# Trunk with gated convolution, state-space, cross-attention and feed-forward stages

A Trainium2 kernel in Tile, and a series of changes to it. Each change is traced through the code, then its result is given.

Weights stream in as pieces, each split on ScalarE and VectorE into a high and a low part, and TensorE forms three products per tile in PSUM. Every half piece is one slot and ends in `pump`, which first runs deferred calls and then steps background generators (`ssm`, `conv`, `gelu`) that issue their instructions between those of the matmuls. A generator steps while its credit, its wait slot and the shared `spare` allow it; a positive yield is charged as cost, a negative one is a wait in slots. `mix` spreads `ssm` at slot 24, `conv` at slot 48 and `gelu` at slot 176, drains `conv` at slot 176, and drains `ssm` and then `gelu` at slot 192. The results of `ssm` travel to `gelu` through the DRAM tile `yd`, and dependencies and slot releases follow the order in which the code issues the instructions.

## The inputs

The reference program's inputs, by name, type and shape:

~~~text
x: float32 [1, 256, 2048]
mem: float32 [1, 256, 2048]
mix_norm_g: float32 [1, 2048]
w_in: float32 [1, 2048, 7168]
conv_dw_w: float32 [1, 31, 1024]
conv_dw_b: float32 [1, 1024]
conv_ln_g: float32 [1, 1024]
conv_ln_b: float32 [1, 1024]
conv_w_pw: float32 [1, 1024, 2048]
ssm_a_re: float32 [1, 64, 64]
ssm_a_im: float32 [1, 64, 64]
ssm_log_dt: float32 [1, 64]
ssm_b_re: float32 [1, 64, 64, 16]
ssm_b_im: float32 [1, 64, 64, 16]
ssm_c_re: float32 [1, 64, 16, 64]
ssm_c_im: float32 [1, 64, 16, 64]
ssm_d: float32 [1, 1024]
ssm_w_glu: float32 [1, 1024, 4096]
w_out: float32 [1, 2048, 2048]
xa_norm_g: float32 [1, 2048]
mem_norm_g: float32 [1, 2048]
xa_w_q: float32 [1, 2048, 2048]
xa_w_kv: float32 [1, 2048, 4096]
xa_w_o: float32 [1, 2048, 2048]
ffn_norm_g: float32 [1, 2048]
ffn_w_up: float32 [1, 2048, 11264]
ffn_dw_w: float32 [1, 3, 11264]
ffn_w_down: float32 [1, 5632, 2048]
final_norm_g: float32 [2048]
~~~

## The kernel

This version passes the check below. Parts that the changes do not touch are left out, as marked.

~~~python
import math
from contextlib import ExitStack
import concourse.bass as bass
import concourse.tile as tile
from concourse import mybir
from concourse._compat import with_exitstack
F32 = mybir.dt.float32
F32R = mybir.dt.float32r
AF = mybir.ActivationFunctionType
ALU = mybir.AluOpType
AX = mybir.AxisListType
PSUM = bass.MemoryType.PSUM
DRAM = bass.MemoryType.DRAM
D = 2048
T = 256
EPS = 1e-6
MAGIC = 12582912.0
TWO_PI = 6.2831850
C1 = 6.28125
C2 = 0.0019353071795864769
PAIRS = (range(0, 6), range(6, 11))
XSCALE = 1.0 / math.sqrt(512.0)
PC = {}
_o = 0
for _n, _w in (("mix_g", 16), ("xa_g", 16), ("mem_g", 16), ("ffn_g", 16), ("fin_g", 16),
               ("cdw", 248), ("cdb", 8), ("lng", 8), ("lnb", 8), ("sd", 8),
               ("a_re", 32), ("a_im", 32), ("ldt", 32), ("fdw", 264)):
    PC[_n] = (_o, _o + _w)
    _o += _w
PCOLS = _o
CCOLS = 128 + 128 + 64
class Body:
    AHEAD = 2
    RAW = 3
    ROOM = 1.5
    def __init__(self, ctx, tc, i, out):
        self.ctx, self.tc, self.i, self.out = ctx, tc, i, out
        nc = self.nc = tc.nc
        self.const = ctx.enter_context(tc.tile_pool(name="const", bufs=1))
        self.wp = ctx.enter_context(tc.tile_pool(name="wp", bufs=1))
        self.xa = ctx.enter_context(tc.tile_pool(name="xa", bufs=1))
        self.sp = ctx.enter_context(tc.tile_pool(name="sp", bufs=1))
        self.mmp = ctx.enter_context(tc.tile_pool(name="mmp", bufs=2, space=PSUM))
        self.axp = ctx.enter_context(tc.tile_pool(name="axp", bufs=4, space=PSUM))
        self.dp = ctx.enter_context(tc.tile_pool(name="dp", bufs=1, space=DRAM))
        self.bg, self.later = [], []
        self.slot = self.loaded = self.prepped = 0
        self.raws, self.split = {}, {}
        self.spare = 0.0
        self.n = 0
        self.plan = self.order()
    def order(self):
        o = []
        def g(w, blocks, kqs):
            o.extend((w, nb, kq) for nb in blocks for kq in kqs)
        k4, k2 = range(4), range(2)
        g("w_in", (4, 5, 2, 0, 3, 1, *range(6, 14)), k4)
        g("xa_w_kv", range(8), k4)
        g("conv_w_pw", range(4), k2)
        for b in range(4):
            g("ssm_w_glu", (4 + b, b), k2)
        g("w_out", range(4), k4)
        g("xa_w_q", range(4), k4)
        g("xa_w_o", (0, 1), range(3))
        g("xa_w_o", (0, 1), (3,))
        g("xa_w_o", (2, 3), k4)
        for pairs in PAIRS:
            for q in pairs:
                g("ffn_w_up", (q, 11 + q), k4)
            g("ffn_w_down", range(4), pairs)
        return o
    def nm(self, s):
        self.n += 1
        return f"{s}_{self.n}"
    def st(self, shape=(128, 4, 256), dt=F32, tag="st", bufs=3):
        return self.sp.tile(list(shape), dt, tag=tag, name=self.nm(tag), bufs=bufs)
    def xc(self):
        return self.st(tag="xc", bufs=2)
    def aux(self):
        return self.axp.tile([128, 512], F32, tag="aux", name=self.nm("aux"))
    def par(self, name, j=0, n=1):
        a = PC[name][0] + j
        return self.prm[:, a:a + n]
    def setup(self):
        nc = self.nc
        self.cst = self.const.tile([128, CCOLS], F32, name="cst")
        self.prm = self.const.tile([128, PCOLS], F32, name="prm")
        self.col = self.const.tile([128, 4], F32, name="col")
        self.ident = self.cst[:, 0:128]
        self.ones = self.cst[:, 128:256]
        self.tv = self.cst[:, 256:320]
        nc.vector.memset(self.col[:, 0:1], EPS)
        nc.vector.memset(self.col[:, 1:2], math.pi / 2)
        self.epsc = self.col[:, 0:1]
        self.hpic = self.col[:, 1:2]
        nc.scalar.activation(self.col[:, 2:3], self.col[:, 0:1], AF.Tanh)
    def defer(self, k, fn, us=0.0):
        self.later.append((self.slot + k, us, fn))
    def spread(self, gen, cost, until):
        self.bg.append([gen, cost, until, 0.0, 0])
        return gen
    def step(self, b):
        try:
            c = next(b[0])
            if c < 0:
                b[4] = self.slot - c
                return 0.0
            b[1] -= c
            b[3] -= c
            return c
        except StopIteration:
            self.bg.remove(b)
            return 0.0
    def pump(self):
        self.spare = min(self.spare, 0.0) + self.ROOM
        for x in [x for x in self.later if x[0] <= self.slot]:
            self.later.remove(x)
            self.spare -= x[1]
            x[2]()
        for b in list(self.bg):
            b[3] += max(b[1], 0.5) / max(1, b[2] - self.slot)
        for b in list(self.bg):
            while b in self.bg and b[3] > 0 and b[4] <= self.slot and self.spare > 0:
                self.spare -= self.step(b)
        self.slot += 1
    def drain(self, g):
        for b in list(self.bg):
            if b[0] is g:
                while b in self.bg:
                    self.step(b)
    def load(self, n):
        while self.loaded < min(n, len(self.plan)):
            w, nb, kq = self.plan[self.loaded]
            raw = self.wp.tile([128, 4, 512], F32, tag="raw", name=self.nm("raw"), bufs=self.RAW)
            if self.loaded == 0:
                for h in range(2):
                    self.nc.sync.dma_start(out=raw[:, 2 * h:2 * h + 2, :], in_=self.i[w][nb, kq][:, 2 * h:2 * h + 2, :])
            else:
                self.nc.sync.dma_start(out=raw, in_=self.i[w][nb, kq])
            self.raws[self.loaded] = raw
            self.loaded += 1
    def prep(self, upto):
        nc = self.nc
        while self.prepped <= upto and self.prepped < 2 * len(self.plan):
            s = self.prepped
            i, h = divmod(s, 2)
            if h == 0:
                self.load(i + self.RAW)
            hi, lo = (self.wp.tile([128, 2, 512], F32R, tag=t, name=self.nm(t), bufs=self.AHEAD + 1) for t in ("hi", "lo"))
            src = self.raws[i][:, 2 * h:2 * h + 2, :]
            nc.scalar.copy(hi, src)
            nc.vector.tensor_sub(lo, src, hi.bitcast(F32))
            self.split[s] = hi, lo
            if h == 1:
                del self.raws[i]
            self.prepped += 1
    def piece(self, w, nb, kq):
        for h in range(2):
            assert self.plan[self.slot // 2] == (w, nb, kq) and self.slot % 2 == h
            self.prep(self.slot + self.AHEAD)
            hi, lo = self.split.pop(self.slot)
            for k in range(2):
                yield 2 * h + k, hi[:, k, :], lo[:, k, :]
            self.pump()
    def mm_piece(self, ps, w, nb, kq, xh, xl, first, last):
        nc = self.nc
        for kt, wh, wl in self.piece(w, nb, kq):
            for ct in range(4):
                o = ps[:, ct // 2, (ct % 2) * 256:(ct % 2) * 256 + 256]
                c = slice(ct * 128, ct * 128 + 128)
                st = first and kt == 0 and ct % 2 == 0
                nc.tensor.matmul(o, wh[:, c], xh[:, kt, :], start=st, stop=False, skip_group_check=True)
                nc.tensor.matmul(o, wh[:, c], xl[:, kt, :], start=False, stop=False, skip_group_check=True)
            for ct in range(4):
                o = ps[:, ct // 2, (ct % 2) * 256:(ct % 2) * 256 + 256]
                c = slice(ct * 128, ct * 128 + 128)
                nc.tensor.matmul(o, wl[:, c], xh[:, kt, :], start=False, stop=last and kt == 3, skip_group_check=True)
    def mm_tile(self):
        return self.mmp.tile([128, 2, 512], F32, tag="mm", name=self.nm("mm"))
    def gemm(self, w, nb, xs, kqs=None, after=None):
        ps = self.mm_tile()
        kqs = list(range(len(xs))) if kqs is None else kqs
        for n, kq in enumerate(kqs):
            self.mm_piece(ps, w, nb, kq, xs[n][0], xs[n][1], n == 0, n == len(kqs) - 1)
            if after is not None:
                after(n)
        return ps.rearrange("p a (b t) -> p (a b) t", b=2)
    def gemm_tok(self, w, nb, xs):
        nc = self.nc
        ps = self.mm_tile()
        for n, (xh, xl) in enumerate(xs):
            for kt, wh, wl in self.piece(w, nb, n):
                for mt in range(2):
                    m = slice(mt * 128, mt * 128 + 128)
# ... lines 195 to 201 left out
    def split_tiles(self, pool, tag, c, bufs=1):
        return tuple(pool.tile([128, 4, 256], F32R, tag=f"{tag}{x}{c}", name=self.nm(tag + x), bufs=bufs)
                     for x in "hl")
    def norm_split(self, src, gname, c, hi, lo):
        nc = self.nc
        for j in range(4):
            nc.scalar.activation(hi[:, j, :], src[:, j, :], AF.Copy, scale=self.par(gname, 4 * c + j))
        for j in range(4):
            nc.vector.scalar_tensor_tensor(out=lo[:, j, :], in0=src[:, j, :], scalar=self.par(gname, 4 * c + j),
                                           in1=hi[:, j, :].bitcast(F32), op0=ALU.mult, op1=ALU.subtract)
        self.spare -= 1.6
    def plain_split(self, src, hi, lo):
        self.nc.scalar.copy(hi, src)
        self.nc.vector.tensor_sub(lo, src, hi.bitcast(F32))
        self.spare -= 1.1
    def sq_acc(self, src, acc, first):
        nc = self.nc
        if first:
            nc.scalar.activation(acc, src, AF.Square)
        else:
            sq = self.st()
            nc.scalar.activation(sq, src, AF.Square)
            self.defer(1, lambda: nc.vector.tensor_add(acc, acc, sq), 1.1)
    def acc_tile(self):
        return self.sp.tile([128, 4, 256], F32, tag="acc", name=self.nm("acc"), bufs=1)
    def rs_tile(self):
        return self.sp.tile([128, 256], F32, tag="rs", name=self.nm("rs"), bufs=3)
    def fold(self, acc):
        nc = self.nc
        nc.vector.tensor_add(acc[:, 0:2, :], acc[:, 0:2, :], acc[:, 2:4, :])
        nc.vector.tensor_add(acc[:, 0, :], acc[:, 0, :], acc[:, 1, :])
        return acc[:, 0, :]
    def colsum(self, s):
        ps = self.aux()
        self.nc.tensor.matmul(ps[:, 0:256], self.ones, s, start=True, stop=True)
        return ps[:, 0:256]
    def root(self, ps, n, rs):
        nc = self.nc
        sd = self.rs_tile()
        nc.scalar.activation(sd, ps, AF.Sqrt, scale=1.0 / n, bias=self.epsc)
        nc.vector.reciprocal(rs, sd)
    def rs_later(self, acc, n, at):
        rs = self.rs_tile()
        box = []
        self.defer(at[0], lambda: self.fold(acc), 1.0)
        self.defer(at[1], lambda: box.append(self.colsum(acc[:, 0, :])))
        self.defer(at[2], lambda: self.root(box[0], n, rs), 1.7)
        return rs
    def bc4(self, rs):
        return rs.unsqueeze(1).to_broadcast([128, 4, 256])
    def scaled(self, out, ps, rs):
        self.nc.vector.tensor_tensor(out=out, in0=ps, in1=self.bc4(rs), op=ALU.mult)
        self.spare -= 1.2
    def store(self, dst, src, k=1):
        self.defer(k, lambda: self.nc.sync.dma_start(out=dst, in_=src))
    def ssm_prep(self, P):
        nc, par = self.nc, self.par
        v = nc.vector
        W = P.tile([128, 32, 32], F32, tag="co", name="ssw", bufs=1)
        k = [0]
        def new():
            k[0] += 1
            return W[:, k[0] - 1, :]
        def new4():
            k[0] += 4
            return W[:, k[0] - 4:k[0], :]
# ... lines 268 to 280 left out
        fk = P.tile([128, 4, 32], F32, name="fk")
        mg = P.tile([128, 4, 32], F32, name="mg")
# ... lines 283 to 325 left out
        self.apr, self.api, self.apn = (P.tile([128, 32, 3], F32, name=x) for x in ("apr", "api", "apn"))
        self.zpr, self.zpi = (P.tile([128, 32, 5], F32, name=x) for x in ("zpr", "zpi"))
# ... lines 328 to 343 left out
    def ssm_tiles(self, P):
        nc = self.nc
        self.bp = P.tile([128, 2, 4, 4, 32], F32, name="bp")
        self.ca = [P.tile([128, 2, 4, 5, 32], F32, name=f"ca{x}") for x in range(2)]
        self.tp = [P.tile([128, 4, 4, 32], F32, name=f"tp{x}") for x in range(2)]
        self.xx = P.tile([128, 2, 4, 64], F32, name="xx")
        self.rr = P.tile([128, 4, 64], F32, name="rr")
        for t in [self.bp, self.xx, self.rr] + self.ca + self.tp:
            nc.gpsimd.memset(t, 0.0)
    def ssm(self, P):
# ... lines 354 to 357 left out
        def load(b):
            raws[b] = P.tile([128, 4, 4, 16], F32, tag="bcraw", name=self.nm("bcraw"), bufs=2)
            nc.sync.dma_start(out=raws[b], in_=self.i["bc"][b])
        def prod(b, pw, x, n):
            m = P.tile([128, 4, 5, 16], F32, tag="cm", name=self.nm("cm"), bufs=2)
            o = m[:, :, 0:n, :]
            v.tensor_tensor(out=o, in0=pw[:, 4 * b:4 * b + 4, :].unsqueeze(3).to_broadcast([128, 4, n, 16]),
                            in1=x.unsqueeze(2).to_broadcast([128, 4, n, 16]), op=ALU.mult)
            return o
        def put(dst, x, y, f):
            for g in range(2):
                h = slice(64 * g, 64 * g + 64)
                f(dst[h, :, :, 16 * g:16 * g + 16], x[h], y[h])
        def setup_b(b):
            br, bi = raws[b][:, 0], raws[b][:, 1]
            for g in range(2):
                h = slice(64 * g, 64 * g + 64)
                nc.scalar.copy(self.bp[h, 0, :, 3, 16 * g:16 * g + 16], br[h])
                nc.scalar.mul(self.bp[h, 1, :, 3, 16 * g:16 * g + 16], bi[h], -1.0)
            put(self.bp[:, 0, :, 0:3], prod(b, self.apr, br, 3), prod(b, self.api, bi, 3), v.tensor_sub)
            yield 1.1
            put(self.bp[:, 1, :, 0:3], prod(b, self.apn, br, 3), prod(b, self.apr, bi, 3), v.tensor_sub)
            yield 1.1
        def setup_c(b):
            cr, ci = raws[b][:, 2], raws[b][:, 3]
            ca = self.ca[b % 2]
            x, y = prod(b, self.zpr, cr, 5), prod(b, self.zpi, ci, 5)
            yield 0.8
            put(ca[:, 0], x, y, v.tensor_sub)
            yield 0.8
            x, y = prod(b, self.zpr, ci, 5), prod(b, self.zpi, cr, 5)
            yield 0.8
            put(ca[:, 1], x, y, v.tensor_add)
            yield 0.8
        def turn_b(b):
            ps = [self.aux() for _ in range(2)]
            for ri in range(2):
                for p in range(4):
                    nc.tensor.transpose(ps[ri][:, p * 128:p * 128 + 128], self.bp[:, ri, p].rearrange("p i c -> p (i c)"), self.ident)
            yield -1
            bt[b] = P.tile([128, 2, 4, 128], F32, tag="bt", name=self.nm("bt"), bufs=1)
            for ri in range(2):
                nc.scalar.copy(bt[b][:, ri], ps[ri].rearrange("p (q s) -> p q s", q=4))
        def direct(b):
            ca, tp = self.ca[b % 2], self.tp[b % 2]
            ps = self.aux()
            for p in range(4):
                for ri in range(2):
                    nc.tensor.matmul(ps[:, p * 32:p * 32 + 32], self.bp[:, ri, p].rearrange("p i c -> p (i c)"),
                                     ca[:, ri, p, 0, :], start=ri == 0, stop=ri == 1)
            yield -1
            gs = P.tile([128, 4, 32], F32, tag="gs", name=self.nm("gs"), bufs=2)
            nc.scalar.copy(gs, ps[:, 0:128].rearrange("p (q c) -> p q c", q=4))
            yield -1
            for j in range(4):
                nc.sync.dma_start(out=tp[0:32 * (j + 1), :, j, :], in_=gs[32 * (3 - j):128, :, :])
        load(0)
        load(1)
        yield -3
        yield from setup_b(0)
        yield from setup_c(0)
        yield -1
        yield from turn_b(0)
        yield from direct(0)
        for b in range(8):
            p4 = slice(4 * b, 4 * b + 4)
            nxt = b + 1 < 8
            ph, rd = (P.tile(B4, F32, tag=t, name=self.nm(t), bufs=1) for t in ("ph", "rd"))
            sn, cs = (P.tile(B4, F32, tag=t, name=self.nm(t), bufs=1) for t in ("tsn", "tcs"))
            v.tensor_tensor(out=ph, in0=self.tv.unsqueeze(1).to_broadcast(B4),
                            in1=self.f4[:, p4].unsqueeze(2).to_broadcast(B4), op=ALU.mult)
            v.tensor_scalar(rd, ph, MAGIC, MAGIC, ALU.add, ALU.subtract)
            v.tensor_sub(ph, ph, rd)
            yield 0.9
            if nxt:
                yield from setup_b(b + 1)
            nc.scalar.activation(sn, ph, AF.Sin, scale=TWO_PI)
            nc.scalar.activation(rd, ph, AF.Abs)
            nc.scalar.activation(cs, rd, AF.Sin, scale=-TWO_PI, bias=self.hpic)
            nc.scalar.copy(self.rr[:, :, 1:64], self.r4[:, p4].unsqueeze(2).to_broadcast([128, 4, 63]))
            bu = self.aux()
            for ri in range(2):
                for p in range(4):
                    o = ri * 256 + p * 64
                    nc.tensor.matmul(bu[:, o:o + 64], bt[b][:, ri, p, :], self.up[:, 4 * b + p, :], start=True, stop=True)
            yield -2
            bu2 = bu.rearrange("p (r t) -> p r t", r=2)
            csb = cs.rearrange("p q t -> p (q t)").unsqueeze(1).to_broadcast([128, 2, 256])
            snb = sn.rearrange("p q t -> p (q t)").unsqueeze(1).to_broadcast([128, 2, 256])
            t1, t2, bb, ww = (P.tile([128, 2, 256], F32, tag=t, name=self.nm(t), bufs=1) for t in ("t1", "t2", "bb", "ww"))
            v.tensor_mul(t1, bu2, csb)
            v.tensor_mul(t2, bu2, snb)
            yield 1.3
            v.tensor_sub(bb[:, 0], t1[:, 0], t2[:, 1])
            v.tensor_add(bb[:, 1], t1[:, 1], t2[:, 0])
            yield 0.7
            rf = self.rr.rearrange("p q t -> p (q t)")
            for ri in range(2):
                v.tensor_tensor_scan(ww[:, ri], rf, bb[:, ri], 0.0, ALU.mult, ALU.add)
            yield 1.2
            if nxt:
                yield from turn_b(b + 1)
            v.tensor_mul(t1, ww, csb)
            v.tensor_mul(t2, ww, snb)
            yield 1.2
            q4 = lambda x: x.rearrange("p (q t) -> p q t", q=4)[:, :, 0:63]
            v.tensor_add(self.xx[:, 0, :, 1:64], q4(t1[:, 0]), q4(t2[:, 1]))
            v.tensor_sub(self.xx[:, 1, :, 1:64], q4(t1[:, 1]), q4(t2[:, 0]))
            yield 0.7
            if nxt:
                yield from setup_c(b + 1)
            else:
                yield -1
            ca, tp = self.ca[b % 2], self.tp[b % 2]
            yps = self.aux()
            for p in range(4):
                o = yps[:, p * 64:p * 64 + 64]
                nc.tensor.matmul(o, tp[:, p].rearrange("p j c -> p (j c)"), self.up[:, 4 * b + p, :], start=True, stop=False)
                for ri in range(2):
                    nc.tensor.matmul(o, ca[:, ri, p, 1:5, :].rearrange("p j c -> p (j c)"), self.xx[:, ri, p, :], start=False, stop=ri == 1)
            yield -1
            ys = P.tile(B4, F32, tag="ys", name=self.nm("ys"), bufs=2)
            nc.scalar.copy(ys, yps[:, 0:256].rearrange("p (q t) -> p q t", q=4))
            yield -1
            for j in range(4):
                nc.sync.dma_start(out=self.yd[b, :, j, :].rearrange("(q c) t -> c q t", q=4), in_=ys[32 * j:32 * j + 32])
            if nxt:
                yield from direct(b + 1)
                if b + 2 < 8:
                    load(b + 2)
    def gelu(self, P):
        nc = self.nc
        gh = P.tile([128, 8, 256], F32R, tag="h", name="gh", bufs=1)
        gl = P.tile([128, 8, 256], F32R, tag="co", name="gl", bufs=1)
        self.gs = [(gh[:, 4 * c:4 * c + 4, :], gl[:, 4 * c:4 * c + 4, :]) for c in range(2)]
        for c in range(2):
            u, y = self.xc(), self.xc()
            nc.sync.dma_start(out=u, in_=self.ud[512 * c:512 * c + 512].rearrange("(k p) i t -> p k (i t)", p=128))
            nc.sync.dma_start(out=y, in_=self.yd[4 * c:4 * c + 4].rearrange("k p i t -> p k (i t)"))
            yield -2
            for k in range(4):
                nc.vector.scalar_tensor_tensor(out=y[:, k, :], in0=u[:, k, :], scalar=self.par("sd", 4 * c + k), in1=y[:, k, :],
                                               op0=ALU.mult, op1=ALU.add)
            yield 1.6
            for k in range(4):
                nc.scalar.activation(u[:, k, :].rearrange("p (t i) -> p i t", i=4),
                                     y[:, k, :].rearrange("p (i t) -> p i t", i=4), AF.Gelu_apprx_tanh)
            nc.scalar.copy(self.gs[c][0], u)
            yield -1
            nc.vector.tensor_sub(self.gs[c][1], u, self.gs[c][0].bitcast(F32))
            yield 1.2
    def conv(self, P):
        nc = self.nc
        v = nc.vector
        co = P.tile([128, 8, 256], F32, tag="co", name="co", bufs=1)
        for k in range(8):
            for j in range(31):
                w = self.cw[:, k * 31 + j:k * 31 + j + 1]
                if j == 0:
                    v.tensor_scalar(co[:, k, :], self.h[:, k, 0:256], w, self.par("cdb", k), ALU.mult, ALU.add)
                else:
                    v.scalar_tensor_tensor(out=co[:, k, :], in0=self.h[:, k, j:j + 256], scalar=w, in1=co[:, k, :],
                                           op0=ALU.mult, op1=ALU.add)
                yield 0.4
        t = self.st()
        v.tensor_add(t, co[:, 0:4, :], co[:, 4:8, :])
        yield 1.1
        s = self.fold(t)
        yield 1.0
        yield -1
        ps = self.colsum(s)
        yield -1
        mb = self.rs_tile()
        nc.scalar.mul(mb, ps, 1.0 / 1024)
        yield -1
        sq = []
        for c in range(2):
            x = co[:, 4 * c:4 * c + 4, :]
            v.tensor_sub(x, x, self.bc4(mb))
            yield 1.1
            yield -1
            sq.append(self.st())
            nc.scalar.activation(sq[c], x, AF.Square)
        yield -1
        v.tensor_add(sq[0], sq[0], sq[1])
        yield 1.1
        s = self.fold(sq[0])
        yield 1.0
        yield -1
        ps = self.colsum(s)
        yield -1
        rs = self.rs_tile()
        self.root(ps, 1024, rs)
        yield 1.7
        ch = P.tile([128, 8, 256], F32R, tag="ch", name="ch", bufs=1)
        cl = P.tile([128, 8, 256], F32R, tag="cl", name="cl", bufs=1)
        self.cs = [(ch[:, 4 * c:4 * c + 4, :], cl[:, 4 * c:4 * c + 4, :]) for c in range(2)]
        for c in range(2):
            x = co[:, 4 * c:4 * c + 4, :]
            v.tensor_mul(x, x, self.bc4(rs))
            yield 1.1
            t = self.st()
            for k in range(4):
                nc.scalar.activation(t[:, k, :], x[:, k, :], AF.Silu, scale=self.par("lng", 4 * c + k),
                                     bias=self.par("lnb", 4 * c + k))
            nc.scalar.copy(self.cs[c][0], t)
            yield -1
            v.tensor_sub(self.cs[c][1], t, self.cs[c][0].bitcast(F32))
            yield 1.1
    def mix(self):
        nc, i = self.nc, self.i
        v = nc.vector
        with self.tc.tile_pool(name="p1", bufs=1) as P:
            ng = PC["cdw"][0]
            nc.sync.dma_start(out=self.prm[:, 0:ng], in_=i["prm"][:, 0:ng])
            xs, xr = [], []
            acc = self.acc_tile()
            def load_x(c):
                x = self.xc() if c < 2 else self.st()
                nc.sync.dma_start(out=x, in_=i["x"][:, 4 * c:4 * c + 4, :])
                xr.append(x)
            def split_x(c):
                xs.append(self.split_tiles(self.xa, "a", c))
                self.norm_split(xr[c], "mix_g", c, *xs[c])
            load_x(0)
            self.load(1)
            load_x(1)
            self.load(2)
            load_x(2)
            nc.sync.dma_start(out=self.cst, in_=i["cst"])
            load_x(3)
            split_x(0)
            self.prep(1)
            nc.sync.dma_start(out=self.prm[:, ng:], in_=i["prm"][:, ng:])
            self.sq_acc(xr[0], acc, True)
            split_x(1)
            self.ssm_tiles(P)
            h = self.h = P.tile([128, 8, 286], F32, tag="h", name="h", bufs=1)
            nc.gpsimd.memset(h[:, :, 0:30], 0.0)
            def first(n):
                if n == 0:
                    self.sq_acc(xr[1], acc, False)
                    split_x(2)
                if n == 1:
                    self.sq_acc(xr[2], acc, False)
                    split_x(3)
                    self.sq_acc(xr[3], acc, False)
                    self.rs_at = self.rs_later(acc, D, (2, 3, 3))
            self.cw = P.tile([128, 248], F32, name="cw")
            self.up = P.tile([128, 32, 64], F32, name="up")
            ud = self.ud = self.dp.tile([1024, 4, 64], F32, name="ud")
            self.yd = self.dp.tile([8, 128, 4, 64], F32, name="yd")
            rs1 = P.tile([128, 256], F32, name="rs1")
            def put_u(b, ub):
                db = ud[512 * b:512 * b + 512]
                self.store(db.rearrange("(k p) i t -> p k (i t)", p=128), ub)
                for q in range(4):
                    self.store(self.up[32 * q:32 * q + 32, 16 * b:16 * b + 16, :], db[:, q, :].rearrange("(q c) t -> c q t", c=32), 4)
            for b in range(2):
                ps = self.gemm("w_in", 4 + b, xs, range(4), after=first if b == 0 else None)
                if b == 0:
                    v.tensor_copy(rs1, self.rs_at)
                    v.tensor_scalar(self.cw, self.par("cdw", 0, 248), 0.5, None, ALU.mult)
                    prep = self.spread(self.ssm_prep(P), 9.0, 18)
                ub = self.st()
                for k in range(4):
                    v.tensor_tensor(out=ub[:, k, :].rearrange("p (i t) -> p t i", i=4),
                                    in0=ps[:, k, :].rearrange("p (t i) -> p t i", i=4),
                                    in1=rs1.rearrange("p (t i) -> p t i", i=4), op=ALU.mult)
                self.spare -= 1.6
                put_u(b, ub)
            ssm = None
            for b in range(2):
                ps = self.gemm("w_in", 2 + b, xs)
                if b == 0:
                    self.drain(prep)
                    ssm = self.spread(self.ssm(P), 96.0, 176)
                th = self.st()
                self.scaled(th, ps, rs1)
                nc.scalar.activation(th, th, AF.Tanh, scale=0.5)
                ps = self.gemm("w_in", b, xs)
                a = self.st()
                self.scaled(a, ps, rs1)
                v.scalar_tensor_tensor(out=h[:, 4 * b:4 * b + 4, 30:286], in0=th, scalar=1.0, in1=a, op0=ALU.add, op1=ALU.mult)
                self.spare -= 1.1
            conv = self.spread(self.conv(P), 114.0, 166)
            gd = self.dp.tile([8, 128, 1024], F32, name="gd")
            ms, mr = [], []
            def load_m(c):
                mr.append(self.xc())
                nc.sync.dma_start(out=mr[c], in_=i["mem"][:, 4 * c:4 * c + 4, :])
            def split_m(c):
                ms.append(self.split_tiles(self.xa, "a", c))
                self.norm_split(mr[c], "mem_g", c, *ms[c])
                self.sq_acc(mr[c], macc, c == 0)
                if c + 2 < 4:
                    self.defer(1, lambda: load_m(c + 2))
            macc = self.acc_tile()
            for b in range(8):
                if b == 7:
                    load_m(0)
                    load_m(1)
                ps = self.gemm("w_in", 6 + b, xs, after=(lambda n: split_m(n - 1) if n else None) if b == 7 else None)
                g = self.st()
                self.scaled(g, ps, rs1)
                nc.scalar.activation(g, g, AF.Tanh, scale=0.5)
                self.store(gd[b], g.rearrange("p k t -> p (k t)"))
            self.kd = self.dp.tile([4, 128, 1024], F32, name="kd")
            self.vd = self.dp.tile([4, 128, 1024], F32, name="vd")
            rsc = P.tile([128, 4], F32, name="rsc")
            box = []
            def mem_cols():
                pc = self.aux()
                for mt in range(2):
                    nc.tensor.matmul(pc[:, 2 * mt:2 * mt + 2], macc[:, 0, mt * 128:mt * 128 + 128], self.ones[:, 0:2], start=True, stop=True)
                box.append(pc)
            def mem_root():
                nc.scalar.activation(rsc, box[0][:, 0:4], AF.Sqrt, scale=1.0 / D, bias=self.epsc)
                v.reciprocal(rsc, rsc)
            def mem_last(n):
                if n == 0:
                    split_m(3)
                    box2.append(self.rs_later(macc, D, (2, 3, 4)))
                    self.defer(3, mem_cols)
                    self.defer(4, mem_root)
            box2 = []
            for b in range(4):
                ps = self.gemm("xa_w_kv", b, ms, range(4), after=mem_last if b == 0 else None)
                t = self.st()
                self.scaled(t, ps, box2[0])
                self.store(self.kd[b], t.rearrange("p k t -> p (k t)"))
            for b in range(4):
                ps = self.gemm_tok("xa_w_kv", 4 + b, ms)
                t = self.st([128, 2, 512])
                for mt in range(2):
                    nc.scalar.activation(t[:, mt, :], ps[:, mt, :], AF.Copy, scale=rsc[:, 2 * mt:2 * mt + 1])
                self.store(self.vd[b], t.rearrange("p k t -> p (k t)"))
            self.drain(conv)
            gelu = self.spread(self.gelu(P), 6.0, 190)
            def load_g(b):
                g = P.tile([128, 4, 256], F32, tag="gt", name=self.nm("gt"), bufs=1)
                nc.sync.dma_start(out=g, in_=gd[b].rearrange("p (k t) -> p k t", k=4))
                return g
            ts = []
            g = load_g(0)
            for b in range(4):
                ps = self.gemm("conv_w_pw", b, self.cs)
                t = self.xa.tile([128, 4, 256], F32, tag=f"al{b}", name=self.nm("t1"), bufs=1)
                v.scalar_tensor_tensor(out=t, in0=g, scalar=1.0, in1=ps, op0=ALU.add, op1=ALU.mult)
                self.spare -= 1.2
                ts.append(t)
                g = load_g(b + 1)
            self.drain(ssm)
            self.drain(gelu)
            self.m = []
            for b in range(4):
                ps = self.gemm("ssm_w_glu", 4 + b, self.gs)
                tg = self.st()
# ... lines 716 to 726 left out
    def resid(self, b, gname, acc, hl):
        x = self.res[:, 4 * b:4 * b + 4, :]
        if hl is not None:
            self.norm_split(x, gname, b, *hl)
        self.sq_acc(x, acc, b == 0)
    def attend(self, A, xs, rs):
# ... lines 733 to 735 left out
        def t4(tag, dt=F32R, shape=(128, 4, 256), bufs=2):
            return A.tile(list(shape), dt, tag=tag, name=self.nm(tag), bufs=bufs)
        def load(h):
            k = self.xc()
            nc.sync.dma_start(out=k, in_=self.kd[h].rearrange("p (k t) -> p k t", k=4))
            kv[h] = t4("kh"), t4("kl")
            self.defer(2, lambda: self.plain_split(k, *kv[h]))
        def loadv(h):
            x = self.xc()
            nc.sync.dma_start(out=x, in_=self.vd[h].rearrange("p (k t) -> p k t", k=4))
            hl = t4("vh", bufs=1), t4("vl", bufs=1)
            self.defer(2, lambda: self.plain_split(x, *hl))
            kv[h] += tuple(y.rearrange("p a t -> p (a t)").rearrange("p (m n) -> p m n", m=2) for y in hl)
        def query(h, after=None):
            ps = self.gemm("xa_w_q", h, xs, after=after)
            q = self.st()
            self.scaled(q, ps, rs)
            qs[h] = t4("qh"), t4("ql")
            self.plain_split(q, *qs[h])
# ... lines 755 to 766 left out
        def soft1(h):
            ps = sm[h]
            c = A.tile([128, 8], F32, tag="cc", name=self.nm("cc"), bufs=2)
            v.tensor_reduce(c[:, 0:2], ps.rearrange("p (a m) -> p a m", a=2), AX.X, ALU.max)
            v.tensor_scalar(c[:, 2:4], c[:, 0:2], -XSCALE, None, ALU.mult)
            p = t4("p", F32, (128, 2, 256), 1)
            for tt in range(2):
                nc.scalar.activation(p[:, tt, :], ps[:, tt * 256:tt * 256 + 256], AF.Exp, scale=XSCALE,
                                     bias=c[:, 2 + tt:3 + tt], accum_out=c[:, 4 + tt:5 + tt])
            sm[h] = p, c
        def soft2(h):
            p, c = sm[h]
            v.reciprocal(c[:, 6:8], c[:, 4:6])
            for tt in range(2):
                v.tensor_scalar(p[:, tt, :], p[:, tt, :], c[:, 6 + tt:7 + tt], None, ALU.mult)
        def turn(h):
            pt = pts[h] = self.aux()
            for mt in range(2):
                for tt in range(2):
                    o = mt * 256 + tt * 128
                    nc.tensor.transpose(pt[:, o:o + 128], sm[h][0][:, tt, mt * 128:mt * 128 + 128], self.ident)
        def psplit(h):
            ph, pl = (t4(x, shape=(128, 2, 256), bufs=1) for x in ("pth", "ptl"))
            self.plain_split(pts[h].rearrange("p (a t) -> p a t", a=2), ph, pl)
            pts[h] = ph, pl
# ... lines 792 to 805 left out
        def osplit(h):
            os_[h] = self.split_tiles(self.xa, "a", h)
            for half in range(2):
                self.plain_split(pvs[h][half].rearrange("p (a t) -> p a t", a=2), os_[h][0][:, 2 * half:2 * half + 2, :],
                                 os_[h][1][:, 2 * half:2 * half + 2, :])
        def head(h, at):
            self.defer(1, lambda: loadv(h))
            for k, fn, us in zip(at, (score, soft1, soft2, turn, psplit, mixv, osplit), (0, 0.8, 0.6, 0, 0, 0, 0)):
                self.defer(k, lambda fn=fn: fn(h), us)
        w = "xa_w_o"
        pss = {}
        def outp(b, kq):
            if kq == 0:
                pss[b] = self.mm_tile()
            self.mm_piece(pss[b], w, b, kq, os_[kq][0], os_[kq][1], kq == 0, kq == 3)
            if kq == 3:
                done(b, pss[b].rearrange("p a (b t) -> p (a b) t", b=2))
        acc = self.acc_tile()
        xs2 = []
        def done(b, ps):
            x = self.res[:, 4 * b:4 * b + 4, :]
            v.tensor_add(x, ps, x)
            self.spare -= 1.2
            hl = self.split_tiles(self.xb, "b", b)
            xs2.append(hl)
            self.resid(b, "ffn_g", acc, hl)
        def nxt(h):
            def f(n):
                if n == 1:
                    load(h)
            return f
# ... lines 837 to 850 left out
    def ffn(self, F, xs, rs):
        nc = self.nc
        v = nc.vector
        buf = [[F.tile([128, 4, 258], F32, name=f"up{a}{b}") for b in range(2)] for a in range(2)]
# ... lines 855 to 857 left out
        def taps(c, u, s, q, ks):
            for k in ks:
                for tap in (1, 2):
                    v.scalar_tensor_tensor(out=c[:, k, :], in0=u[:, k, tap:tap + 256], scalar=self.par("fdw", (44 * s + 4 * q + k) * 3 + tap),
                                           in1=c[:, k, :], op0=ALU.mult, op1=ALU.add)
        def gate(cv, hl):
            v.tensor_mul(cv[1], cv[0], cv[1])
            self.plain_split(cv[1], *hl)
        acc = self.acc_tile()
        for pairs in PAIRS:
            act = []
            for q in pairs:
                cv = []
                for s in range(2):
# ... lines 872 to 874 left out
                    c = F.tile([128, 4, 256], F32, tag=f"cv{s}", name=self.nm("cv"), bufs=2)
                    for k in range(4):
                        nc.scalar.activation(c[:, k, :], u[:, k, 0:256], AF.Copy, scale=self.par("fdw", (44 * s + 4 * q + k) * 3))
                    self.defer(1, lambda c=c, u=u, s=s, q=q: taps(c, u, s, q, (0, 1)), 1.6)
                    self.defer(2, lambda c=c, u=u, s=s, q=q: taps(c, u, s, q, (2, 3)), 1.6)
                    cv.append(c)
                n = len(act)
                hl = self.split_tiles(self.xa, "a", n) if n < 4 else self.split_tiles(F, "f", n)
                self.defer(3, lambda c=cv[0]: nc.scalar.activation(c, c, AF.Silu))
                self.defer(4, lambda cv=cv, hl=hl: gate(cv, hl), 1.2)
                act.append(hl)
            last = pairs[-1] == 10
            for b in range(4):
                ps = self.gemm("ffn_w_down", b, act, list(pairs))
                x = self.res[:, 4 * b:4 * b + 4, :]
                v.tensor_add(x, ps, x)
                self.spare -= 1.2
                if last:
                    self.resid(b, None, acc, None)
                    for k in range(4):
                        nc.scalar.activation(x[:, k, :], x[:, k, :], AF.Copy, scale=self.par("fin_g", 4 * b + k))
        while self.later:
            self.slot += 1
            self.pump()
# ... lines 899 to 905 left out
    def run(self):
        with self.tc.manual_schedule():
            self.whole()
    def whole(self):
# ... lines 910 to 913 left out
        with self.tc.tile_pool(name="p2", bufs=1) as P2:
            self.res = P2.tile([128, 16, 256], F32, name="res")
# ... lines 916 to 929 left out
            with self.tc.tile_pool(name="pa", bufs=1) as A:
                xs, rs = self.attend(A, xs, rs)
            with self.tc.tile_pool(name="pf", bufs=1) as F:
                self.ffn(F, xs, rs)
@with_exitstack
def trunk_kernel(ctx: ExitStack, tc: tile.TileContext, ins, out):
    Body(ctx, tc, ins, out).run()
def _pieces(w):
    import numpy as np
    k, n = w.shape
    return np.ascontiguousarray(w.reshape(k // 512, 4, 128, n // 512, 512).transpose(3, 0, 2, 1, 4))
def _cols(a):
    a = a.reshape(-1, a.shape[-1])
    return a.reshape(a.shape[0], -1, 128).transpose(2, 1, 0).reshape(128, -1)
# ... lines 944 to 951 left out
    def pairs(a):
        return a.reshape(32, 128).T
# ... lines 954 to 971 left out
def kernel(**inputs):
# ... lines 973 to 978 left out
    for k, a in d.items():
        arrays[f"in_{k}_dram"] = a
        ins[k] = nc.dram_tensor(f"in_{k}_dram", a.shape, mybir.dt.from_np(a.dtype), kind="ExternalInput").ap()
    out = nc.dram_tensor("out_dram", (128, 16, 256), F32, kind="ExternalOutput").ap()
# ... lines 983 to 988 left out
~~~

## The check

Each version is built for the chip and then run in the instruction-level simulator with its race detector on. The run must end, and the outputs must be finite and agree with the reference within bounds. A version can fail by a data race (a PSUM bank conflict among them), a semaphore race, a deadlock, NaN or inf, wrong values, a read of memory that it has not written, or a refusal by the build. The simulator fills memory that was never written with NaN and refuses most reads of bytes that still belong to an earlier tile. Tile gives a tile its slot at its first write; tiles of one tag take their slots in the order in which the code first writes them, while other ready work may be reordered; a deadlock over slots is found when the kernel is built.

## Change 1, to the kernel above

~~~diff
--- before.py
+++ after.py
@@ -481,6 +481,7 @@
             yield -1
             for j in range(4):
                 nc.sync.dma_start(out=self.yd[b, :, j, :].rearrange("(q c) t -> c q t", q=4), in_=ys[32 * j:32 * j + 32])
+            self.ys_done = b + 1
             if nxt:
                 yield from direct(b + 1)
                 if b + 2 < 8:
@@ -640,7 +641,7 @@
                 self.scaled(a, ps, rs1)
                 v.scalar_tensor_tensor(out=h[:, 4 * b:4 * b + 4, 30:286], in0=th, scalar=1.0, in1=a, op0=ALU.add, op1=ALU.mult)
                 self.spare -= 1.1
-            conv = self.spread(self.conv(P), 114.0, 166)
+            conv = self.spread(self.conv(P), 114.0, 158)
             gd = self.dp.tile([8, 128, 1024], F32, name="gd")
             ms, mr = [], []
             def load_m(c):
~~~

The change records `b + 1` in a new attribute `self.ys_done` after `ssm` issues its stores to `yd`, and lowers the target slot of `conv` from 166 to 158. Two things are to be checked: whether every store of `ssm` into `yd[4 * c:4 * c + 4]` is issued before `gelu` loads that range, and whether the `st` tiles in `sq` are released without waiting on a later `st` tile's first write.

`ssm` joins at slot 24 and `conv` at slot 48, and `for b in list(self.bg):` keeps that order, so `ssm` steps first. Its yields sum to 91.2 against 96.0 spread up to slot 176: 0.63 a slot, covered by slot 169. One `b` costs 11.4 and takes about 14 slots at 1.5 with its waits, while credit allows 18; the difference absorbs foreground charges. The second load of `gelu` needs credit above 1.6 + 1.2 = 2.8, and 6/14 + 6/13 + 6/12 + 6/11 + 6/10 gives only 2.54 through slot 180. So the stores of `b` = 3 and `b` = 7 are issued before their loads, which wait for them.

Tag `st` has three slots. `conv` first writes `sq[0]` after 99.2 + 1.1 + 1.0 + 1.1 = 102.4 of yields; 114/(158 − slot) over slots 48 to 112 is at most 101.2. That puts `sq` past slot 112, where `split_m(2)` and `g` hold two. Afterwards the foreground holds one at a time, read by a call deferred one slot. One plus two fits, and `conv` reads both `sq` tiles for the last time before its next `st`.

Verdict: it passes the check.

Result: the version passed the check.

## Change 2, on top of change 1

~~~diff
--- before.py
+++ after.py
@@ -32,7 +32,7 @@
 class Body:
     AHEAD = 2
     RAW = 3
-    ROOM = 1.5
+    ROOM = 1.9
     def __init__(self, ctx, tc, i, out):
         self.ctx, self.tc, self.i, self.out = ctx, tc, i, out
         nc = self.nc = tc.nc
@@ -119,7 +119,7 @@
             x[2]()
         for b in list(self.bg):
             b[3] += max(b[1], 0.5) / max(1, b[2] - self.slot)
-        for b in list(self.bg):
+        for b in sorted(self.bg, key=lambda b: b[2]):
             while b in self.bg and b[3] > 0 and b[4] <= self.slot and self.spare > 0:
                 self.spare -= self.step(b)
         self.slot += 1
@@ -492,6 +492,8 @@
         gl = P.tile([128, 8, 256], F32R, tag="co", name="gl", bufs=1)
         self.gs = [(gh[:, 4 * c:4 * c + 4, :], gl[:, 4 * c:4 * c + 4, :]) for c in range(2)]
         for c in range(2):
+            while self.ys_done < 4 * c + 4:
+                yield -1
             u, y = self.xc(), self.xc()
             nc.sync.dma_start(out=u, in_=self.ud[512 * c:512 * c + 512].rearrange("(k p) i t -> p k (i t)", p=128))
             nc.sync.dma_start(out=y, in_=self.yd[4 * c:4 * c + 4].rearrange("k p i t -> p k (i t)"))
~~~

The change raises `ROOM` to 1.9, makes `pump` step background generators by earliest target slot, and makes `gelu` yield until `self.ys_done` reaches `4 * c + 4`. Two things are to be checked: whether the `st` tiles in `conv`'s `sq` get their last reads before a later `st` tile needs their slots, and whether `self.ys_done` is set before `gelu` reads it and reaches each bound.

Tag `st` has three slots. `conv` first writes `sq[0]` after 248 × 0.4 + 1.1 + 1.0 + 1.1 = 102.4 of yields, and its credit, 114/(158 − slot) summed over slots 48 to 112, is at most 101.2 whatever `ROOM` is. So `sq` comes after the pump of slot 112, the place where `split_m(2)` and `g` hold two `st` tiles. Later foreground tiles come one at a time, each read by a call deferred one slot. With `sq` that makes three, and `colsum(s)` has read `sq[0]` before `conv` writes another `st`.

`ssm` sets `self.ys_done = b + 1` after the four stores of each `b`, first after 16.8 of yields and 12 slots of waits. From slot 48 to 176 the room is 128 × 1.9 = 243; `conv` takes 111.7 and foreground charges 29, so the attribute exists when `gelu` starts at slot 176. `yield -1` costs nothing and resumes one slot later. `self.drain(ssm)` precedes `self.drain(gelu)`, so the value reaches 8, the larger bound, and the second drain ends.

Verdict: it passes the check.

Result: the version passed the check.

## Change 3, on top of change 2

~~~diff
--- before.py
+++ after.py
@@ -32,7 +32,7 @@
 class Body:
     AHEAD = 2
     RAW = 3
-    ROOM = 1.9
+    ROOM = 1.7
     def __init__(self, ctx, tc, i, out):
         self.ctx, self.tc, self.i, self.out = ctx, tc, i, out
         nc = self.nc = tc.nc
~~~

The change lowers `ROOM` from 1.9 to 1.7, so each call of `pump` has less budget for background generators. Two things are to be checked: whether `gelu` loads each range of `yd` only after `ssm` has issued all its stores there, and whether the `st` tiles that `conv` holds in `sq` get their last reads before a later `st` tile needs their slots.

`gelu` loads `yd[4 * c:4 * c + 4]` only once `self.ys_done` is at least `4 * c + 4`, and `ssm` sets that to `b + 1` below the four stores of `b`. A value of 4 or 8 therefore means `b` = 3 or `b` = 7 has been issued, whatever `ROOM` is, and the load waits for those writes. The attribute is first set after 16.8 of yields and 12 slots of waits. From slot 48 to 176 the room is 128 × 1.7 = 217.6; `conv` takes 111.7 and foreground charges 29, leaving about 77, so it exists when `gelu` starts. `self.drain(ssm)` comes before `self.drain(gelu)`, so the loop ends.

`conv` writes `sq[0]` after 102.4 of yields. Its credit through slot 112, 114/(158 − slot) summed from slot 48, is at most 101.2, and a smaller `ROOM` cannot raise that bound. The two foreground `st` tiles of slot 112, from `split_m(2)` and `g`, are read in the deferred calls of slot 113, ahead of any generator. After that one foreground tile and two `sq` tiles fill the three slots, and `colsum(s)` frees `sq[0]` before the next `st` of `conv`.

Verdict: it passes the check.

Result: the version passed the check.

## Change 4, on top of change 2

~~~diff
--- before.py
+++ after.py
@@ -32,7 +32,7 @@
 class Body:
     AHEAD = 2
     RAW = 3
-    ROOM = 1.9
+    ROOM = 1.7
     def __init__(self, ctx, tc, i, out):
         self.ctx, self.tc, self.i, self.out = ctx, tc, i, out
         nc = self.nc = tc.nc
@@ -643,7 +643,7 @@
                 self.scaled(a, ps, rs1)
                 v.scalar_tensor_tensor(out=h[:, 4 * b:4 * b + 4, 30:286], in0=th, scalar=1.0, in1=a, op0=ALU.add, op1=ALU.mult)
                 self.spare -= 1.1
-            conv = self.spread(self.conv(P), 114.0, 158)
+            conv = self.spread(self.conv(P), 114.0, 166)
             gd = self.dp.tile([8, 128, 1024], F32, name="gd")
             ms, mr = [], []
             def load_m(c):
~~~

The change lowers `ROOM` from 1.9 to 1.7 and moves the target slot of `conv` from 158 to 166. Two things are to be checked: whether the `st` tiles held in `sq` across the yields of `conv` get their last reads before a later `st` tile needs their slots, and whether `ssm` has issued its stores to `yd` before `gelu` passes its test of `self.ys_done`.

`conv` reaches its first write of `sq[0]` after 248 × 0.4 + 1.1 + 1.0 + 1.1 = 102.4 of yields. With target 166 its credit, 114/(166 − slot) summed over slots 48 to 112, is at most 90.7, so it is still among the taps while `split_m(2)` and `g` hold two `st` tiles at slot 112. From then on foreground `st` tiles come singly, each read through a call deferred one slot. If `self.drain(conv)` at slot 176 issues the `sq` part, one tile `t` still awaits its store: one plus two makes the three slots of the tag. The add, `fold` and `colsum(s)` need no new `st` tile and come before the next one.

The test in `gelu` asks for 4, then 8, and `ssm` writes `b + 1` below the stores of that `b`. The first write needs 16.8 of yields; slots 48 to 176 give 217.6, of which `conv` takes 111.7 and foreground charges 29, so the attribute exists at slot 176. `self.drain(ssm)` leaves 8 before `self.drain(gelu)` steps the loop, so both loads follow their stores.

Verdict: it passes the check.

Result: the version passed the check.

## Change 5, to the kernel above

~~~diff
--- before.py
+++ after.py
@@ -119,7 +119,7 @@
             x[2]()
         for b in list(self.bg):
             b[3] += max(b[1], 0.5) / max(1, b[2] - self.slot)
-        for b in list(self.bg):
+        for b in sorted(self.bg, key=lambda b: b[2]):
             while b in self.bg and b[3] > 0 and b[4] <= self.slot and self.spare > 0:
                 self.spare -= self.step(b)
         self.slot += 1
~~~

The change makes `pump` step the background generators in order of their target slots instead of the order in which they were added. Two things are to be checked: whether the `st` tiles in `conv`'s `sq` get their last reads before a later `st` tile needs their slots, and whether `ssm` issues all its stores into `yd[4 * c:4 * c + 4]` before `gelu` loads that range.

`conv` writes `sq[0]` after 102.4 of yields, and 114/(166 − slot) over slots 48 to 112 credits at most 90.7. So `sq` comes after slot 112, where `split_m(2)` and `g` hold two `st` tiles; later the foreground holds one, and three slots suffice.

Targets are 166 for `conv` and 176 for `ssm`, so the sorted loop lets `conv` spend first. The stores of `b` = 7 follow 91.2 of yields in `ssm`, of which credit allows about 17 by slot 48. From slot 48 to `self.drain(ssm)` at slot 192, 144 pumps give 216; foreground charges take 33 and `conv` 111.7. That leaves `ssm` near 88, and `min(self.spare, 0.0)` drops more whenever it waits.

`gelu` joins at slot 176. A pump in which `ssm` waits leaves it `spare`; each `b` has seven such pumps, `gelu` needs at most five, and its credit passes 2.8 by slot 182. It therefore loads `yd[4:8]` before slot 192, ahead of the stores of `b` = 7, and reads memory never written, which is NaN.

Verdict: it produces NaN or inf.

Result: the version produced NaN or inf.

~~~text
NonfiniteError: yd_153 has 131072 nan elements, 100%
~~~

## Change 6, on top of change 1

~~~diff
--- before.py
+++ after.py
@@ -32,7 +32,7 @@
 class Body:
     AHEAD = 2
     RAW = 3
-    ROOM = 1.5
+    ROOM = 1.7
     def __init__(self, ctx, tc, i, out):
         self.ctx, self.tc, self.i, self.out = ctx, tc, i, out
         nc = self.nc = tc.nc
@@ -119,7 +119,7 @@
             x[2]()
         for b in list(self.bg):
             b[3] += max(b[1], 0.5) / max(1, b[2] - self.slot)
-        for b in list(self.bg):
+        for b in sorted(self.bg, key=lambda b: b[2]):
             while b in self.bg and b[3] > 0 and b[4] <= self.slot and self.spare > 0:
                 self.spare -= self.step(b)
         self.slot += 1
~~~

The change raises `ROOM` from 1.5 to 1.7 and makes `pump` step the background generators in order of their target slots. Two things are to be checked: whether `ssm` issues all its stores into `yd[4 * c:4 * c + 4]` before `gelu` loads that range, and whether the `st` tiles in `conv`'s `sq` get their last reads before a later `st` tile needs their slots.

With targets 158 and 176 the sorted loop steps `conv` before `ssm`. Slots 48 to 160 give 112 × 1.7 = 190.4; foreground charges take 29 and `conv` 111.7, leaving 50. A `b` costs `ssm` 11.4, and in its seven waiting slots `min(self.spare, 0.0)` drops about 1.7 − 1.04 each, so a `b` uses 16 of the room. Fifty pays for 3.1 of them: added to the at most 17 that credit allows by slot 48, `ssm` stands near 52 at slot 160. A `b` then takes at least 11 slots, so the 32 slots to `self.drain(ssm)` at 192 bring it to about 85. The stores of `b` = 7 need 91.2.

`gelu`, added at slot 176, steps in the pumps where `ssm` waits, and its credit passes 2.8 by slot 182. Its loop goes straight to the loads, so it reads `yd[4:8]` while `yd[7]` has never been written and holds NaN.

The `sq` tiles add no fault: `conv` needs 102.4 to write `sq[0]`, its credit through slot 112 is at most 101.2, and afterwards one foreground `st` tile plus two fits three slots.

Verdict: it produces NaN or inf.

Result: the version produced NaN or inf.

~~~text
NonfiniteError: yd_153 has 98304 nan elements, 75%
~~~
